# A change to a kernel

A Trainium2 kernel in raw Bass. Each change is traced through the code before it is run; then its result is given, and at the end why.

## The inputs

From the reference program:

~~~python
D_MODEL = 2048
BATCH = 1
SEQ = 256
DEPTH = 2
N_EVEN = (DEPTH + 1) // 2
N_ODD = DEPTH // 2
EPS = 1e-6
ROPE_THETA = 10000.0
Q_BLOCK = 128
A_HEADS = 8
A_HALF_DIM = 64
A_V_DIM = 2 * A_HALF_DIM
A_WIDTH = A_HEADS * A_V_DIM
B_HEADS = 8
B_HEAD_DIM = 128
B_WIDTH = B_HEADS * B_HEAD_DIM
AB_IN = 3 * A_WIDTH + 3 * B_WIDTH
AB_OUT = A_WIDTH + B_WIDTH
C_Q_HEADS = 32
C_KV_HEADS = 4
C_HEAD_DIM = 64
WINDOW = 128
C_KV_WIDTH = C_KV_HEADS * C_HEAD_DIM
C_OUT = C_Q_HEADS * C_HEAD_DIM
C_IN = C_OUT + 2 * C_KV_WIDTH
D_FF = 4 * D_MODEL
kernel_name = 'hybrid_diffattn_stickbreak_swa_sink_trunk'
_drawn_inputs = setup_inputs
def setup_inputs(seed: int = 0) -> dict:
    key = jax.random.key(seed)
    ks = jax.random.split(key, 16)
    f32 = jnp.float32
    def nrm(k, shape, scale):
        return jax.random.normal(k, shape, f32) * scale
    return {
        'x': nrm(ks[0], (BATCH, SEQ, D_MODEL), 1.0),
        'positions': jnp.tile(jnp.arange(SEQ, dtype=jnp.int32)[None, :], (BATCH, 1)),
        'norm_mix': 1.0 + nrm(ks[1], (DEPTH, D_MODEL), 0.02),
        'norm_mlp': 1.0 + nrm(ks[2], (DEPTH, D_MODEL), 0.02),
        'norm_final': 1.0 + nrm(ks[3], (D_MODEL,), 0.02),
        'w_in_ab': nrm(ks[4], (N_EVEN, D_MODEL, AB_IN), D_MODEL ** -0.5),
        'w_out_ab': nrm(ks[5], (N_EVEN, AB_OUT, D_MODEL), AB_OUT ** -0.5),
        'lambda_q1': nrm(ks[6], (N_EVEN, A_HALF_DIM), 0.1),
        'lambda_k1': nrm(ks[7], (N_EVEN, A_HALF_DIM), 0.1),
        'lambda_q2': nrm(ks[8], (N_EVEN, A_HALF_DIM), 0.1),
        'lambda_k2': nrm(ks[9], (N_EVEN, A_HALF_DIM), 0.1),
        'diff_subln': 1.0 + nrm(ks[10], (N_EVEN, A_V_DIM), 0.02),
        'w_in_c': nrm(ks[11], (N_ODD, D_MODEL, C_IN), D_MODEL ** -0.5),
        'w_out_c': nrm(ks[12], (N_ODD, C_OUT, D_MODEL), C_OUT ** -0.5),
        'sinks': nrm(ks[13], (N_ODD, C_Q_HEADS), 1.0),
        'w_up': nrm(ks[14], (DEPTH, D_MODEL, D_FF), D_MODEL ** -0.5),
        'w_down': nrm(ks[15], (DEPTH, D_FF, D_MODEL), D_FF ** -0.5),
    }
def setup_inputs(seed=0):
    import zlib
    import numpy as np
    out = dict(_drawn_inputs(seed))
    spreads = {}
    factors = {'norm_final': 2.947,
     'lambda_q1': 4.097,
     'lambda_k2': 8.0,
     'diff_subln': 4.701,
     'sinks': 3.525}
    for name, (base, spread) in spreads.items():
        noise = np.random.default_rng([zlib.crc32(name.encode()), seed]).standard_normal(out[name].shape)
        drawn = base * np.exp(spread * noise) if base else spread * noise
        out[name] = __import__('jax').numpy.asarray(drawn.astype(out[name].dtype))
    for name, factor in factors.items():
        out[name] = (out[name] * factor).astype(out[name].dtype)
    return out
~~~

## The kernel

This version passes the check below. Parts that the changes do not touch are left out, as marked.

~~~python
from contextlib import ExitStack
import numpy as np
import concourse.bass as bass
from concourse import mybir
F32 = mybir.dt.float32
F32R = mybir.dt.float32r
I32 = mybir.dt.int32
ALU = mybir.AluOpType
ACT = mybir.ActivationFunctionType
AX_X = mybir.AxisListType.X
P = 128
D = 2048
S = 256
TB = S // P
KT = D // P
STEPS = 8
SK = KT // STEPS
LOADS = 4
LK = KT // LOADS
RING = 4
W = 512
WA = 384
NC = D // W
D_FF = 4 * D
SUPER = D_FF // D
HEADS_A, HEADS_B = 8, 8
HEADS = HEADS_A + HEADS_B
GROUPS, PAIRS = 4, 4
DH = 64
EPS = 1e-6
NEG = -1e30
LAM_INIT = 0.8 - 0.6
SCALE_A = DH ** -0.5
# ... lines 34 to 37 left out
U_C = U_MLP0 + 2 * NC * SUPER
U_OC = U_C + 1 + GROUPS
U_MLP1 = U_OC + NC
U_END = U_MLP1 + 2 * NC * SUPER
# ... lines 42 to 46 left out
T_C = T_X2 + NC
T_X3 = T_C + GROUPS
# ... lines 49 to 54 stand in the diff
        def sb(name, shape, dt=F32):
            return ctx.enter_context(nc.sbuf_tensor(name, shape, dt))
        def sem(name):
            return ctx.enter_context(nc.semaphore(name))
        x_sb = sb("x_sb", [P, TB, D])
        X_hi, X_lo = sb("X_hi", [P, KT, S], F32R), sb("X_lo", [P, KT, S], F32R)
        Y_hi, Y_lo = sb("Y_hi", [P, KT, S], F32R), sb("Y_lo", [P, KT, S], F32R)
        raw = sb("raw", [P, LOADS, LK * W])
        w_hi = sb("w_hi", [P, RING, SK * W], F32R)
        w_lo = sb("w_lo", [P, RING, SK * W], F32R)
        ident = sb("ident", [P, P])
        band = sb("band", [P, 3 * P])
        full = sb("full", [P, 3 * P])
        strict = sb("strict", [P, 3 * P])
        strict01 = sb("strict01", [P, P])
        neg_tri = sb("neg_tri", [P, P])
        neg_one = sb("neg_one", [P, P])
        norm_g = sb("norm_g", [P, 4, KT])
        lam_in = sb("lam_in", [P, 4, DH])
        lam = sb("lam", [P, 8])
        subln_s = sb("subln_s", [P, 2])
        sink_in = sb("sink_in", [P, 2 * GROUPS * PAIRS])
        sink8 = sb("sink8", [P, GROUPS * PAIRS, 4])
        half_pow = sb("half_pow", [P, 2])
        pos_i = sb("pos_i", [P, TB], I32)
        pos_f = sb("pos_f", [P, TB])
        inv_freq = sb("inv_freq", [P, DH // 2])
        ang = sb("ang", [P, TB, DH // 2])
        turns_i = sb("turns_i", [P, TB, DH // 2], I32)
        turns_f = sb("turns_f", [P, TB, DH // 2])
        cos = sb("cos", [P, TB, DH // 2])
        sin = sb("sin", [P, TB, DH // 2])
        nsin = sb("nsin", [P, TB, DH // 2])
        ss = sb("ss", [P, 5, TB, NC])
        ms = sb("ms", [P, 5, TB])
        rstd = sb("rstd", [P, 5, TB])
        junk = sb("junk", [P, TB, W])
        junk2 = sb("junk2", [P, TB, P])
        proj = sb("proj", [P, 2, TB * W])
        rot = sb("rot", [P, TB * W])
        rot2 = sb("rot2", [P, TB * W])
# ... lines 96 to 104 left out
        krot = sb("krot", [P, TB, GROUPS * DH])
# ... lines 106 to 112 stand in the diff
        d_c = [small[:, 28 + 4 * i:32 + 4 * i] for i in range(2)]
# ... lines 114 to 118 left out
        def qkv(par):
            return proj[:, par, 0:TB * WA].rearrange("p (t c) -> p t c", t=TB)
# ... lines 121 to 127 stand in the diff
        w_landed = [sem(f"w_landed{j}") for j in range(LOADS)]
        hi_ready, lo_ready = sem("hi_ready"), sem("lo_ready")
        steps_done = sem("steps_done")
        proj_ready = sem("proj_ready")
        x_added = sem("x_added")
        relu_ready = sem("relu_ready")
        hid_ready = sem("hid_ready")
        turned = sem("turned")
        turn_hi, turn_lo = sem("turn_hi"), sem("turn_lo")
        squared = sem("squared")
        stat_v, stat_ready = sem("stat_v"), sem("stat_ready")
        rope_cos = sem("rope_cos")
        rope_sin = sem("rope_sin")
        rope_ready = sem("rope_ready")
        v_ready, k_ready = sem("v_ready"), sem("k_ready")
        qkT_done, qkT_ready = sem("qkT_done"), sem("qkT_ready")
# ... lines 144 to 148 left out
        pv_done, o_ready = sem("pv_done"), sem("o_ready")
        oss_ready, ors_ready, on_ready = sem("oss_ready"), sem("ors_ready"), sem("on_ready")
        oT_done, y_hi, y_lo = sem("oT_done"), sem("y_hi"), sem("y_lo")
        soft_part, soft_done = sem("soft_part"), sem("soft_done")
        sp_part, sp_ready, zm_ready = sem("sp_part"), sem("sp_ready"), sem("zm_ready")
        w_done, wm_ready, wexp_done = sem("w_done"), sem("wm_ready"), sem("wexp_done")
        c_scores, c_max, c_m, c_d = sem("c_scores"), sem("c_max"), sem("c_m"), sem("c_d")
# ... lines 156 to 162 stand in the diff
            def load(src, first, U, wd, wait):
                for j in range(LOADS):
# ... lines 165 to 181 stand in the diff
                load(w_oab, 4 * i, U_OAB + i, W, True)
            with sp_.Fori(0, 2 * NC * SUPER) as i:
                load(w_mlp, 4 * i, U_MLP0 + i, W, True)
            with sp_.Fori(0, 1 + GROUPS) as i:
# ... lines 186 to 199 stand in the diff
                tiles = k if tiles is None else tiles
                pe.wait_ge(lo_ready, 8 * U + k + 1)
# ... lines 202 to 403 left out
            def hooks_ab(k, par, diff, old, stick, first_stick):
# ... lines 405 to 412 left out
                if diff is not None and k == 3:
                    diff_scores(diff, first=isinstance(diff, int) and diff == 0)
                if stick is not None and k == 4:
# ... lines 416 to 422 stand in the diff
            unit_ab(0, 0, first=True)
# ... lines 424 to 434 left out
            for n in range(NC):
                U, par = U_OAB + n, n % 2
                for k in range(STEPS):
                    step(U, k, par, Ys, W, (y_lo, 2 * k + 2) if n == 0 else None,
                         (proj_ready, U - 1) if n < 2 else (x_added, n - 1))
                    if n == 0:
# ... lines 441 to 452 stand in the diff
                        if n == NC:
                            inputs = (turn_lo, 2 * (T_h + NC * s) + k + 1)
                        if n in (0, 1):
                            free = (x_added, a - 1 + n)
                        elif n < NC + 2:
                            free = (relu_ready, r + n - 1)
                        else:
                            free = (x_added, a + n - NC - 1)
                        step(U, k, par, Xs if up else Ys, W, inputs, free)
                        if n == 0 and first and k == 2:
                            turn(T_in + NC - 1, x_added, a, x_sb[:, :, (NC - 1) * W:NC * W])
                        if 1 <= n <= NC and k == 3:
                            turn(T_h + NC * s + n - 1, hid_ready, r + n, wide((n - 1) % 2))
# ... lines 466 to 476 stand in the diff
                    step(U, k, 0, Xs, W, (turn_lo, 2 * T_X2 + k + 1) if first else None, free)
# ... lines 478 to 502 left out
        def _(act):
# ... lines 504 to 525 left out
            def squares(i, c, ready, value):
                act.wait_ge(ready, value)
                if i or c:
                    act.wait_ge(squared, NC * i + c)
                for t in range(TB):
                    last = act.activation(junk[:, t, :], x_sb[:, t, c * W:(c + 1) * W], ACT.Square,
                                          accum_out=ss[:, i, t, c:c + 1])
                last.then_inc(squared, 1)
            def evacuate(U, par, dst, wd, func, i, done):
                act.wait_ge(steps_done, 8 * U + 8)
                for t in range(TB):
# ... lines 537 to 554 stand in the diff
                    if not isinstance(old, int) or old > 0:
                        act.wait_ge(on_ready, old)
                    act.activation(o_sb[:, :], ps[7][:, 0:S], ACT.Copy).then_inc(o_ready, 1)
                if diff is not None and k == 2:
                    act.wait_ge(qkT_done, diff + 1)
# ... lines 560 to 575 left out
                if stick is not None and k == 2:
# ... lines 577 to 584 left out
                    act.activation(sp_a, sp_a, ACT.Exp, scale=-1.0).then_inc(soft_part, 1)
                    act.wait_ge(soft_part, 2 * j + 2)
                    act.activation(sp_a, sp_a, ACT.Ln, bias=1.0).then_inc(soft_done, 1)
                if stick is not None and k == 4:
                    act.wait_ge(wm_ready, stick - HEADS_A + 1)
                    act.wait_ge(pv_done, stick)
                    act.activation(wT, wm, ACT.Exp).then_inc(wexp_done, 1)
# ... lines 592 to 598 stand in the diff
                    act.wait_ge(pT_done, diff + 1)
# ... lines 600 to 619 stand in the diff
            unit_ab(3, 1, diff=2, old=1)
            with act.Fori(2, HEADS_A // 2) as i:
# ... lines 622 to 630 left out
            for n in range(NC):
                U = U_OAB + n
# ... lines 633 to 640 left out
            def mlp(s, U0, T_in, T_h, adds, relus, norm, first, last, very_last):
                a, r = adds + NC * s, relus + NC * s
# ... lines 643 to 648 stand in the diff
                            squares(norm, NC - 1, x_added, a)
                        if n == 0 and first and k == 3:
                            turn_high(T_in + NC - 1, 4 * (NC - 1), X_hi, norm)
                        if 1 <= n <= NC and k == 4:
                            turn_high(T_h + NC * s + n - 1, 4 * (n - 1), Y_hi)
                        if n > NC and (last or very_last) and k == 1:
# ... lines 655 to 665 stand in the diff
                    mlp(s, U0, T_in, T_h, adds, relus, norm, False, False, False)
# ... lines 667 to 683 left out
            def win_slot(k, g, old):
# ... lines 685 to 688 left out
                if k == 2:
                    act.wait_ge(qkT_done, HEADS + 1 + g)
                    act.activation(kT[:, :], ps[6][:, 0:S], ACT.Copy)
                    for b in range(2):
                        last_ = act.activation(qkT[:, b * 2 * S:(b + 1) * 2 * S], ps[(3, 7)[b]][:, :], ACT.Copy)
                    last_.then_inc(qkT_ready, 1)
                if k >= 5:
                    evac_pT(g, k - 5)
                if k >= 4:
# ... lines 698 to 703 stand in the diff
                    if first and k == 3:
# ... lines 705 to 715 stand in the diff
            with act.Fori(1, GROUPS - 1) as g:
                unit_c(U_C + 2 + g, wide(0), (g, g - 1))
            g = GROUPS - 1
            for n in range(NC):
                U = U_OC + n
                for k in range(STEPS):
# ... lines 722 to 728 left out
                    if n >= 2:
                        for c in ((0, 1) if n == 2 else (2,)):
                            if k == (0, 2, 2)[c]:
# ... lines 732 to 738 stand in the diff
                if k >= STEPS:
                    U, k = U + 1, k - STEPS
                dve.wait_ge(hi_ready, 8 * U + k + 1)
                dve.tensor_tensor(w_lo[:, k % RING, 0:SK * wd],
                                  raw[:, k // 2, (k % 2) * SK * wd:(k % 2 + 1) * SK * wd],
                                  w_hi[:, k % RING, 0:SK * wd].bitcast(F32), ALU.subtract).then_inc(lo_ready, 1)
            def turn_low(n, kt0, A, g=None):
                A_hi, A_lo = A
                for b in range(2):
                    dve.wait_ge(turn_hi, 2 * n + b + 1)
                    if g is None:
                        at = some(kt0 + 2 * b, 2)
                        last = dve.tensor_tensor(A_lo[:, at, :], ps[4 + b][:, :].rearrange("p (a b) -> p a b", a=2),
                                                 A_hi[:, at, :].bitcast(F32), ALU.subtract)
                    else:
                        for q in range(2):
                            kt = kt0 + 2 * b + q
                            last = dve.scalar_tensor_tensor(out=A_lo[:, kt, :], in0=ps[4 + b][:, q * S:(q + 1) * S],
# ... lines 757 to 760 left out
            def add(U, par, n, before, steps=STEPS):
                dve.wait_ge(steps_done, 8 * U + steps)
                if not isinstance(before, int) or before >= NC:
                    dve.wait_ge(x_added, before - NC + 1)
                for t in range(TB):
                    xc = x_sb[:, t, n * W:(n + 1) * W]
                    last = dve.tensor_tensor(xc, ps[2 * par + t][:, :], xc, ALU.add)
                last.then_inc(x_added, 1)
            def stat(i):
                dve.wait_ge(squared, NC * (i + 1))
# ... lines 771 to 821 stand in the diff
                                  cos[:, :, None, :].to_broadcast([P, TB, 2 * groups, DH // 2]),
                                  ALU.mult).then_inc(rope_cos, 1)
            def rope_sum(n, dst, tmp):
                dve.wait_ge(rope_cos, n + 1)
                dve.wait_ge(rope_sin, 2 * n + 2)
                dve.tensor_tensor(dst, dst, tmp, ALU.add).then_inc(rope_ready, 1)
# ... lines 828 to 836 left out
            def slot_ab(k, par, diff=None, old=None, stick=None, first_stick=False):
# ... lines 838 to 864 left out
                if stick is not None and k == 4:
                    dve.wait_ge(w_done, stick - HEADS_A + 1)
                    if not first_stick:
                        dve.wait_ge(wexp_done, stick - HEADS_A)
# ... lines 869 to 875 stand in the diff
                            c = 2 * m + q
                            last = dve.tensor_tensor_reduce(out=sc[:, 0, m, r], in0=ps[5 + m][:, r], in1=full[:, r],
                                                            scale=1.0, scalar=-3.0e38, op0=ALU.add, op1=ALU.max,
                                                            accum_out=mx[:, c:c + 1])
# ... lines 880 to 890 left out
                if diff is not None and k == 5:
# ... lines 892 to 903 left out
                    dve.scalar_tensor_tensor(out=p_sb[:, P:3 * P], in0=sc[:, 0, 1, P:3 * P], scalar=rs[:, 3:4],
                                             in1=p_sb[:, P:3 * P], op0=ALU.mult, op1=ALU.add).then_inc(p_ready, 1)
                if old is not None and k == 4:
                    dve.wait_ge(y_hi, old + 1)
# ... lines 908 to 927 stand in the diff
            unit_ab(2, 0, diff=1, old=0)
# ... lines 929 to 935 left out
                unit_ab(u, None, stick=u - 1)
# ... lines 937 to 948 stand in the diff
                         low=(T_X1 + n - 1, 4 * (n - 1), Xs, 1) if n > 0 else None)
            def mlp(s, U0, T_in, T_h, adds, norm, first, last, very_last):
                a = adds + NC * s
# ... lines 952 to 959 stand in the diff
                            turn_low(T_in + NC - 1, 4 * (NC - 1), Xs, norm)
                        if 1 <= n <= NC and k == 4:
# ... lines 962 to 969 stand in the diff
                    mlp(s, U0, T_in, T_h, adds, norm, False, False, False)
# ... lines 971 to 1063 left out
            added = NC + NC * SUPER
            g = GROUPS - 1
# ... lines 1066 to 1071 stand in the diff
                        if k == 6:
                            evac_pT(g, 1)
# ... lines 1074 to 1087 left out
                            add(U, 0, 0, added, 6)
                    if n >= 2:
# ... lines 1090 to 1115 stand in the diff
            for b in (0, 2):
                cols = slice(b * P, (b + 1) * P)
                keep(band[:, cols], ALU.is_ge, NEG, 1, -1)
                keep(full[:, cols], ALU.is_ge, NEG, 1, -1)
# ... lines 1120 to 1127 stand in the diff
            def rope(n, src, tmp, groups):
# ... lines 1129 to 1178 left out
            def shift(g, j):
                n = PAIRS * g + j
                pool.wait_ge(c_m, n + 1)
                for q, r in ((0, slice(0, P)), (1, slice(P, 3 * P))):
                    v = sc[:, j % 2, :, r]
                    m = M_c[j % 2].rearrange("p (e q) -> p e q", q=2)[:, :, q:q + 1]
                    last = pool.tensor_tensor(v, v, m.to_broadcast([P, 2, r.stop - r.start]), ALU.subtract)
# ... lines 1186 to 1193 left out
            rsqrt(3)
# ... lines 1195 to 1201 stand in the diff
    import concourse.bacc as bacc
# ... lines 1203 to 1209 left out
    w_in_ab, w_in_c, positions = np.asarray(w_in_ab)[0], np.asarray(w_in_c)[0], np.asarray(positions)
# ... lines 1211 to 1215 left out
    mlp = np.concatenate([up, down], axis=2).reshape(-1, D, W)
# ... lines 1217 to 1241 left out
~~~

## The check

Each version is built for the chip and then run in the instruction-level simulator with its race detector on. The run must end, and the outputs must be finite and agree with the reference within bounds. A version can fail by a data race, a semaphore race, a deadlock, NaN or inf, wrong values, a read of memory that it has not written, or a refusal by the build. The simulator fills memory that was never written with NaN and refuses most reads of bytes that still belong to an earlier tile.

## Change 1, to the kernel above

~~~diff
--- before.py
+++ after.py
@@ -49,6 +49,8 @@
 T_H1 = T_X3 + NC
 def some(start, size):
     return slice(start, start + size) if isinstance(start, int) else bass.ds(start, size)
+def stick_pv_at(head):
+    return 5 if isinstance(head, int) and head == HEADS - 1 else 6
 def trunk_kernel(nc, x, positions, norm_t, norm_final, w_ab, w_oab, w_mlp, w_c, w_oc,
                  lambdas, subln, sinks, out):
     with ExitStack() as ctx:
@@ -106,7 +108,7 @@
         k_cur = sb("k_cur", [P, TB, 2, DH])
         v_cur = sb("v_cur", [P, TB, DH + 1])
         ps = [ctx.enter_context(nc.psum_tensor(f"bank{i}", [P, W], F32)) for i in range(8)]
-        final_g = raw[:, 0, :]
+        final_g = [rot[:, :], rot2[:, :]]
         mx, negm, sums, rs = (small[:, 4 * i:4 * i + 4] for i in range(4))
         oss, ors = small[:, 16:18], small[:, 18:20]
         M_c = [small[:, 20 + 4 * i:24 + 4 * i] for i in range(2)]
@@ -121,7 +123,9 @@
         def wide(par):
             return proj[:, par, :].rearrange("p (t c) -> p t c", t=TB)
         consts = sem("consts")
+        pos_landed = sem("pos_landed")
         smalls = sem("smalls")
+        g_landed = sem("g_landed")
         x_landed = [sem(f"x_landed{c}") for c in range(NC)]
         made_part, made = sem("made_part"), sem("made")
         trig_v, trig_a, trig = sem("trig_v"), sem("trig_a"), sem("trig")
@@ -156,7 +160,9 @@
         c_sub, c_exp = sem("c_sub"), sem("c_exp")
         c_pT, c_pT_a, c_pT_v = sem("c_pT"), sem("c_pT_a"), sem("c_pT_v")
         c_pv, c_den, c_on = sem("c_pv"), sem("c_den"), sem("c_on")
-        fin, stored = sem("fin"), sem("stored")
+        times_done = sem("times_done")
+        block_done = sem("block_done")
+        fin_a, fin_v, stored = sem("fin_a"), sem("fin_v"), sem("stored")
         block = ctx.enter_context(nc.Block())
         @block.sync
         def _(sp_):
@@ -165,17 +171,16 @@
                     if wait:
                         sp_.wait_ge(lo_ready, 8 * U - 6 + 2 * j)
                     sp_.dma_start(raw[:, j, 0:LK * wd], src[first + j]).then_inc(w_landed[j], 16)
+            sp_.dma_start(pos_i[:, :], positions).then_inc(pos_landed, 16)
             sp_.dma_start(norm_g[:, :, :], norm_t).then_inc(consts, 16)
             for c in range(NC):
                 sp_.dma_start(x_sb[:, :, c * W:(c + 1) * W],
                               x.rearrange("(t p) d -> p t d", p=P)[:, :, c * W:(c + 1) * W]).then_inc(x_landed[c], 16)
-                if c > 0:
-                    sp_.dma_start(raw[:, c - 1, 0:LK * WA], w_ab[c - 1]).then_inc(w_landed[c - 1], 16)
-            sp_.dma_start(raw[:, NC - 1, 0:LK * WA], w_ab[NC - 1]).then_inc(w_landed[NC - 1], 16)
-            sp_.dma_start(pos_i[:, :], positions).then_inc(smalls, 16)
-            sp_.dma_start(lam_in[:, :, :].rearrange("p a b -> p (a b)"), lambdas).then_inc(smalls, 16)
-            sp_.dma_start(subln_s[:, 0:1], subln).then_inc(smalls, 16)
-            sp_.dma_start(sink_in[:, :], sinks).then_inc(smalls, 16)
+                sp_.dma_start(raw[:, c, 0:LK * WA], w_ab[c]).then_inc(w_landed[c], 16)
+                if c == NC - 2:
+                    sp_.dma_start(lam_in[:, :, :].rearrange("p a b -> p (a b)"), lambdas).then_inc(smalls, 16)
+                    sp_.dma_start(subln_s[:, 0:1], subln).then_inc(smalls, 16)
+                    sp_.dma_start(sink_in[:, :], sinks).then_inc(smalls, 16)
             with sp_.Fori(1, HEADS) as i:
                 load(w_ab, 4 * i, i, WA, True)
             with sp_.Fori(0, NC) as i:
@@ -186,14 +191,17 @@
                 load(w_c, 4 * i, U_C + i, W, True)
             with sp_.Fori(0, NC) as i:
                 load(w_oc, 4 * i, U_OC + i, W, True)
+            sp_.wait_ge(qkT_done, HEADS + GROUPS)
+            for h in range(2):
+                sp_.dma_start(final_g[h], norm_final[:, h * D // 2:(h + 1) * D // 2]).then_inc(g_landed, 16)
             with sp_.Fori(0, 2 * NC * SUPER) as i:
                 load(w_mlp, 4 * (2 * NC * SUPER) + 4 * i, U_MLP1 + i, W, True)
-            sp_.wait_ge(lo_ready, 8 * U_END - 6)
-            sp_.dma_start(final_g, norm_final).then_inc(w_landed[0], 16)
-            for c in range(TB):
-                sp_.wait_ge(fin, c + 1)
-                sp_.dma_start(out.rearrange("(t p) d -> p t d", p=P)[:, c, :], x_sb[:, c, :]).then_inc(stored, 16)
-            sp_.wait_ge(stored, 16 * TB)
+            for t in range(TB):
+                for ready, h in ((fin_a, 0), (fin_v, 1)):
+                    cols = slice(h * D // 2, (h + 1) * D // 2)
+                    sp_.wait_ge(ready, t + 1)
+                    sp_.dma_start(out[t * P:(t + 1) * P, cols], x_sb[:, t, cols]).then_inc(stored, 16)
+            sp_.wait_ge(stored, 16 * 2 * TB)
         @block.tensor
         def _(pe):
             def step(U, k, par, A, wd, inputs=None, free=None, tiles=None):
@@ -416,7 +424,7 @@
                     stick_sum(stick, first_stick)
                 if old is not None and k == 4:
                     diff_oT(old)
-                if stick is not None and k == 6:
+                if stick is not None and k == stick_pv_at(stick):
                     stick_pv(stick, 1 - par, first_stick)
                 if diff is not None and k == 7:
                     diff_pT(diff, first=isinstance(diff, int) and diff == 0)
@@ -441,12 +449,31 @@
                         hooks_ab(k, par, None, None, HEADS - 1, False)
                     elif k == 2:
                         turn(T_X1 + n - 1, x_added, n, x_sb[:, :, (n - 1) * W:n * W])
-            def mlp(s, U0, T_in, T_h, adds, relus, first, last):
+            def last_steps(U):
+                for t in range(TB):
+                    for k in range(STEPS - RING, STEPS):
+                        if t == 0:
+                            pe.wait_ge(lo_ready, 8 * U + k + 1)
+                        for q in range(SK):
+                            kt = SK * k + q
+                            rh = w_hi[:, k % RING, q * W:(q + 1) * W]
+                            rl = w_lo[:, k % RING, q * W:(q + 1) * W]
+                            cols = slice(t * P, (t + 1) * P)
+                            pe.matmul(ps[2 + t][:, :], Y_lo[:, kt, cols], rh, start=False, stop=False)
+                            pe.matmul(ps[2 + t][:, :], Y_hi[:, kt, cols], rl, start=False, stop=False)
+                            prod = pe.matmul(ps[2 + t][:, :], Y_hi[:, kt, cols], rh,
+                                             start=False, stop=(kt == KT - 1))
+                        if t == TB - 1:
+                            prod.then_inc(steps_done, 1)
+                    if t == 0:
+                        prod.then_inc(block_done, 1)
+            def mlp(s, U0, T_in, T_h, adds, relus, first, last, very_last=False):
                 a, r = adds + NC * s, relus + NC * s
                 for n in range(2 * NC):
                     U, par = U0 + 2 * NC * s + n, n % 2
                     up = n < NC
-                    for k in range(STEPS):
+                    final = very_last and n == 2 * NC - 1
+                    for k in range(STEPS - RING if final else STEPS):
                         inputs = None
                         if n == 0 and first:
                             inputs = (turn_lo, 2 * T_in + k + 1)
@@ -466,11 +493,13 @@
                         if n > NC and last and k == 2:
                             turn(T_h + NC * SUPER + n - NC - 1, x_added, a + n - NC,
                                  x_sb[:, :, (n - NC - 1) * W:(n - NC) * W])
+                    if final:
+                        last_steps(U)
             def mlps(U0, T_in, T_h, adds, relus, turns_after):
                 mlp(0, U0, T_in, T_h, adds, relus, True, False)
                 with pe.Fori(1, SUPER - 1) as s:
                     mlp(s, U0, T_in, T_h, adds, relus, False, False)
-                mlp(SUPER - 1, U0, T_in, T_h, adds, relus, False, turns_after)
+                mlp(SUPER - 1, U0, T_in, T_h, adds, relus, False, turns_after, not turns_after)
             mlps(U_MLP0, T_X1, T_H0, NC, 0, True)
             def unit_c(U, hooks, free, first=False):
                 for k in range(STEPS):
@@ -537,18 +566,15 @@
                     last = act.activation(dst[:, t, 0:wd], ps[2 * par + t][:, 0:wd], func,
                                           scale=rstd[:, i, t:t + 1])
                 last.then_inc(done, 1)
+            act.preload_act_table_set("trig_and_small")
+            act.wait_ge(trig_v, 9)
+            act.activation(cos[:, :, :], ang[:, :, :], ACT.Sin, scale=0.5)
+            act.activation(sin[:, :, :], ang[:, :, :], ACT.Sin)
+            act.activation(nsin[:, :, :], ang[:, :, :], ACT.Sin, scale=-1.0).then_inc(trig_a, 1)
             act.wait_ge(consts, 16)
             turn_high(T_X0, 0, X_hi, 0)
             for k in range(RING):
                 split(0, k, WA)
-            def angles():
-                act.wait_ge(trig_v, 9)
-                act.activation(cos[:, :, :], ang[:, :, :], ACT.Sin, scale=0.5)
-                act.activation(sin[:, :, :], ang[:, :, :], ACT.Sin)
-                act.activation(nsin[:, :, :], ang[:, :, :], ACT.Sin, scale=-1.0).then_inc(trig_a, 1)
-                act.preload_act_table_set("natural_log_exp_and_others")
-                act.wait_ge(trig_v, 12)
-                act.activation(lam[:, 2:4], lam[:, 0:2], ACT.Exp).then_inc(trig_a, 1)
             def slot_ab(k, diff=None, old=None, stick=None, first_stick=False):
                 if old is not None and k == 0:
                     act.wait_ge(pv_done, old + 1)
@@ -592,7 +618,7 @@
                 if old is not None and k == 4:
                     act.wait_ge(oT_done, old + 1)
                     act.activation(Y_hi[:, old, :], ps[4][:, 0:S], ACT.Copy, scale=subln_s[:, 1:2]).then_inc(y_hi, 1)
-                if stick is not None and k == 6:
+                if stick is not None and k == stick_pv_at(stick):
                     act.wait_ge(pv_done, stick + 1)
                     act.activation(Y_hi[:, stick, :], ps[7][:, 0:S], ACT.Copy).then_inc(y_hi, 1)
                 if diff is not None and k == 7:
@@ -600,20 +626,23 @@
                     act.activation(pT[:, 0, :], ps[7][:, 0:3 * P], ACT.Copy).then_inc(pT_ready, 1)
             def unit_ab(U, par, wd_next=WA, **heads):
                 for k in range(STEPS):
+                    if k == STEPS - 1:
+                        if isinstance(U, int) and U == 0:
+                            act.wait_ge(stat_ready, 1)
+                        if not isinstance(U, int) or U >= 2:
+                            act.wait_ge(pv_done, U - 1)
+                        evacuate(U, par, qkv(par), WA, ACT.Copy, 0, proj_ready)
                     split(U, k + RING, WA if k + RING < STEPS else wd_next)
                     if isinstance(U, int) and U == 0:
                         if k in (0, 2, 4):
                             turn_high(T_X0 + k // 2 + 1, 4 * (k // 2 + 1), X_hi, 0)
-                        if k == 1:
-                            angles()
-                        if k >= 4:
-                            squares(0, k - 4, x_landed[k - 4], 16)
+                        if 3 <= k <= 6:
+                            squares(0, k - 3, x_landed[k - 3], 16)
+                        if k == 5:
+                            act.preload_act_table_set("natural_log_exp_and_others")
+                            act.wait_ge(trig_v, 12)
+                            act.activation(lam[:, 2:4], lam[:, 0:2], ACT.Exp).then_inc(trig_a, 1)
                     slot_ab(k, **heads)
-                if isinstance(U, int) and U == 0:
-                    act.wait_ge(stat_ready, 1)
-                if not isinstance(U, int) or U >= 2:
-                    act.wait_ge(pv_done, U - 1)
-                evacuate(U, par, qkv(par), WA, ACT.Copy, 0, proj_ready)
             unit_ab(0, 0)
             unit_ab(1, 1, diff=0)
             unit_ab(2, 0, diff=1, old=0)
@@ -643,6 +672,11 @@
                 for n in range(2 * NC):
                     U, par = U0 + 2 * NC * s + n, n % 2
                     for k in range(STEPS):
+                        if k == STEPS - 1 and n < NC:
+                            if n == 0 and first:
+                                act.wait_ge(stat_ready, norm + 1)
+                            act.wait_ge(turned, 2 * (T_h + NC * s + n - 1))
+                            evacuate(U, par, wide(n % 2), W, ACT.Relu, norm, relu_ready)
                         if not (very_last and n == 2 * NC - 1 and k + RING >= STEPS):
                             split(U, k + RING, W)
                         if n == 0 and first and k == 1:
@@ -655,11 +689,6 @@
                             squares(norm + 1, n - NC - 1, x_added, a + n - NC)
                         if n > NC and last and k == 3:
                             turn_high(T_h + NC * SUPER + n - NC - 1, 4 * (n - NC - 1), X_hi, norm + 1)
-                    if n < NC:
-                        if n == 0 and first:
-                            act.wait_ge(stat_ready, norm + 1)
-                        act.wait_ge(turned, 2 * (T_h + NC * s + n - 1))
-                        evacuate(U, par, wide(n % 2), W, ACT.Relu, norm, relu_ready)
             def mlps(U0, T_in, T_h, adds, relus, norm, final):
                 mlp(0, U0, T_in, T_h, adds, relus, norm, True, False, False)
                 with act.Fori(1, SUPER - 1) as s:
@@ -698,6 +727,12 @@
                     exps(g, k - 4)
             def unit_c(U, dst, hooks, first=False):
                 for k in range(STEPS):
+                    if k == STEPS - 1:
+                        if first:
+                            act.wait_ge(stat_ready, 3)
+                        else:
+                            act.wait_ge(rope_ready, U - U_C + HEADS_A)
+                        evacuate(U, 0, dst, W, ACT.Copy, 2, proj_ready)
                     split(U, k + RING, W)
                     if first and k == 1:
                         squares(2, NC - 1, x_added, NC + NC * SUPER)
@@ -705,11 +740,6 @@
                         turn_high(T_X2 + NC - 1, 4 * (NC - 1), X_hi, 2)
                     if hooks is not None:
                         win_slot(k, *hooks)
-                if first:
-                    act.wait_ge(stat_ready, 3)
-                else:
-                    act.wait_ge(rope_ready, U - U_C + HEADS_A)
-                evacuate(U, 0, dst, W, ACT.Copy, 2, proj_ready)
             unit_c(U_C, kv[:, :, :], None, first=True)
             unit_c(U_C + 1, wide(0), None)
             unit_c(U_C + 2, wide(0), (0, None))
@@ -732,7 +762,15 @@
                                 squares(3, c, x_added, NC + NC * SUPER + c + 1)
                                 turn_high(T_X3 + c, 4 * c, X_hi, 3)
             mlps(U_MLP1, T_X3, T_H1, 2 * NC + NC * SUPER, NC * SUPER, 3, True)
-            squares(4, NC - 1, x_added, 2 * NC + 2 * NC * SUPER)
+            for t in range(TB):
+                act.wait_ge(x_added, 2 * (NC + NC * SUPER) + t)
+                act.wait_ge(squared, NC * 5 - 1 + t)
+                act.activation(junk[:, t, :], x_sb[:, t, (NC - 1) * W:D], ACT.Square,
+                               accum_out=ss[:, 4, t, NC - 1:NC]).then_inc(squared, 1)
+                act.wait_ge(stat_ready, 5 + t)
+                act.wait_ge(times_done, 2)
+                act.activation(x_sb[:, t, 0:D // 2], x_sb[:, t, 0:D // 2], ACT.Copy,
+                               scale=rstd[:, 4, t:t + 1]).then_inc(fin_a, 1)
         @block.vector
         def _(dve):
             def split(U, k, wd):
@@ -771,51 +809,57 @@
                 dve.tensor_reduce(ms[:, i, :], ss[:, i, :, :], AX_X, ALU.add).then_inc(stat_v, 1)
                 dve.wait_ge(stat_v, 2 * i + 1)
                 dve.tensor_scalar(ms[:, i, :], ms[:, i, :], 1.0 / D, EPS, ALU.mult, ALU.add).then_inc(stat_v, 1)
+            dve.wait_ge(made, 2)
+            dve.wait_ge(pos_landed, 16)
+            dve.tensor_copy(pos_f[:, :], pos_i[:, :]).then_inc(trig_v, 1)
+            dve.wait_ge(trig_v, 1)
+            for t in range(TB):
+                dve.tensor_scalar(ang[:, t, :], inv_freq[:, :], pos_f[:, t:t + 1], None, ALU.mult).then_inc(trig_v, 1)
+            dve.wait_ge(trig_v, 3)
+            flat = "p t c -> p (t c)"
+            a2, i2, f2 = (v[:, :, :].rearrange(flat) for v in (ang, turns_i, turns_f))
+            dve.tensor_scalar(i2, a2, 1.0 / (2.0 * np.pi), None, ALU.mult).then_inc(trig_v, 1)
+            dve.wait_ge(trig_v, 4)
+            dve.tensor_copy(f2, i2).then_inc(trig_v, 1)
+            parts = [6.28125]
+            parts.append(float(np.float32(np.round((2 * np.pi - parts[0]) * 2 ** 21) / 2 ** 21)))
+            parts.append(float(np.float32(2 * np.pi - parts[0] - parts[1])))
+            for j, part in enumerate(parts):
+                dve.wait_ge(trig_v, 5 + j)
+                dve.scalar_tensor_tensor(out=a2, in0=f2, scalar=-part, in1=a2,
+                                         op0=ALU.mult, op1=ALU.add).then_inc(trig_v, 1)
+            dve.wait_ge(trig_v, 8)
+            lim = 3.1415925
+            dve.tensor_scalar(a2, a2, -lim, lim, ALU.max, ALU.min).then_inc(trig_v, 1)
             dve.wait_ge(consts, 16)
             turn_low(T_X0, 0, (X_hi, X_lo), 0)
             for k in range(RING):
                 split(0, k, WA)
-            def angles():
-                dve.wait_ge(made, 1)
-                dve.wait_ge(smalls, 64)
-                dve.tensor_copy(pos_f[:, :], pos_i[:, :]).then_inc(trig_v, 1)
-                dve.wait_ge(trig_v, 1)
-                for t in range(TB):
-                    dve.tensor_scalar(ang[:, t, :], inv_freq[:, :], pos_f[:, t:t + 1], None, ALU.mult).then_inc(trig_v, 1)
-                dve.wait_ge(trig_v, 3)
-                flat = "p t c -> p (t c)"
-                a2, i2, f2 = (v[:, :, :].rearrange(flat) for v in (ang, turns_i, turns_f))
-                dve.tensor_scalar(i2, a2, 1.0 / (2.0 * np.pi), None, ALU.mult).then_inc(trig_v, 1)
-                dve.wait_ge(trig_v, 4)
-                dve.tensor_copy(f2, i2).then_inc(trig_v, 1)
-                parts = [6.28125]
-                parts.append(float(np.float32(np.round((2 * np.pi - parts[0]) * 2 ** 21) / 2 ** 21)))
-                parts.append(float(np.float32(2 * np.pi - parts[0] - parts[1])))
-                for j, part in enumerate(parts):
-                    dve.wait_ge(trig_v, 5 + j)
-                    dve.scalar_tensor_tensor(out=a2, in0=f2, scalar=-part, in1=a2,
-                                             op0=ALU.mult, op1=ALU.add).then_inc(trig_v, 1)
-                dve.wait_ge(trig_v, 8)
-                lim = 3.1415925
-                dve.tensor_scalar(a2, a2, -lim, lim, ALU.max, ALU.min).then_inc(trig_v, 1)
-                for j in range(2):
-                    dve.tensor_tensor_reduce(out=junk2[:, j, 0:DH], in0=lam_in[:, 2 * j, :], in1=lam_in[:, 2 * j + 1, :],
-                                             scale=1.0, scalar=0.0, op0=ALU.mult, op1=ALU.add,
-                                             accum_out=lam[:, j:j + 1]).then_inc(trig_v, 1)
-                dve.tensor_scalar(subln_s[:, 1:2], subln_s[:, 0:1], 1.0 - LAM_INIT, None, ALU.mult).then_inc(trig_v, 1)
-                for q in range(2):
-                    dve.tensor_scalar(sink8[:, :, :].rearrange("p n (e q) -> p (n e) q", q=2)[:, :, q], sink_in[:, :],
-                                      1.0 / SCALE_A, None, ALU.mult).then_inc(trig_v, 1)
-                dve.wait_ge(trig_a, 1)
-                c2 = cos[:, :, :].rearrange(flat)
-                dve.tensor_tensor(c2, c2, c2, ALU.mult).then_inc(trig_v, 1)
-                dve.wait_ge(trig_v, 15)
-                dve.tensor_scalar(c2, c2, -2.0, 1.0, ALU.mult, ALU.add).then_inc(trig, 1)
-                dve.wait_ge(trig_a, 2)
-                dve.tensor_tensor(lam[:, 4:5], lam[:, 3:4], lam[:, 2:3], ALU.subtract).then_inc(trig_v, 1)
-                dve.wait_ge(trig_v, 16)
-                dve.tensor_scalar(lam[:, 5:6], lam[:, 4:5], LAM_INIT, None, ALU.subtract).then_inc(trig_v, 1)
-                dve.wait_ge(trig_v, 17)
+            def small_tables(k):
+                if k == 1:
+                    dve.wait_ge(trig_a, 1)
+                    c2 = cos[:, :, :].rearrange(flat)
+                    dve.tensor_tensor(c2, c2, c2, ALU.mult).then_inc(trig_v, 1)
+                    dve.wait_ge(trig_v, 10)
+                    dve.tensor_scalar(c2, c2, -2.0, 1.0, ALU.mult, ALU.add).then_inc(trig, 1)
+                if k == 3:
+                    dve.wait_ge(smalls, 48)
+                    for j in range(2):
+                        dve.tensor_tensor_reduce(out=junk2[:, j, 0:DH], in0=lam_in[:, 2 * j, :],
+                                                 in1=lam_in[:, 2 * j + 1, :], scale=1.0, scalar=0.0,
+                                                 op0=ALU.mult, op1=ALU.add,
+                                                 accum_out=lam[:, j:j + 1]).then_inc(trig_v, 1)
+                    dve.tensor_scalar(subln_s[:, 1:2], subln_s[:, 0:1], 1.0 - LAM_INIT, None,
+                                      ALU.mult).then_inc(trig_v, 1)
+                    for q in range(2):
+                        dve.tensor_scalar(sink8[:, :, :].rearrange("p n (e q) -> p (n e) q", q=2)[:, :, q],
+                                          sink_in[:, :], 1.0 / SCALE_A, None, ALU.mult).then_inc(trig_v, 1)
+                if k == 6:
+                    dve.wait_ge(trig_a, 2)
+                    dve.tensor_tensor(lam[:, 4:5], lam[:, 3:4], lam[:, 2:3], ALU.subtract).then_inc(trig_v, 1)
+                    dve.wait_ge(trig_v, 16)
+                    dve.tensor_scalar(lam[:, 5:6], lam[:, 4:5], LAM_INIT, None, ALU.subtract).then_inc(trig_v, 1)
+                    dve.wait_ge(trig_v, 17)
             def rope_x(n, src, dst, groups):
                 blocks = "p t (g d) -> p t g d"
                 dve.tensor_tensor(dst.rearrange(blocks, d=DH // 2), src.rearrange(blocks, d=DH // 2),
@@ -869,7 +913,7 @@
                     dve.wait_ge(zm_ready, stick - HEADS_A + 1)
                     dve.tensor_tensor(wm, ps[6][:, 0:3 * P], zm, ALU.add).then_inc(wm_ready, 1)
                 if diff is not None and k == 3:
-                    dve.wait_ge(made, 1)
+                    dve.wait_ge(made, 3)
                     dve.wait_ge(scores_done, diff + 1)
                     for m in range(2):
                         for q, r in ((0, slice(0, P)), (1, slice(P, 3 * P))):
@@ -908,20 +952,19 @@
                     dve.scalar_tensor_tensor(out=Y_lo[:, old, :], in0=ps[4][:, 0:S], scalar=subln_s[:, 1:2],
                                              in1=Y_hi[:, old, :].bitcast(F32), op0=ALU.mult,
                                              op1=ALU.subtract).then_inc(y_lo, 1)
-                if stick is not None and k == 6:
+                if stick is not None and k == stick_pv_at(stick):
                     dve.wait_ge(y_hi, stick + 1)
                     dve.tensor_tensor(Y_lo[:, stick, :], ps[7][:, 0:S], Y_hi[:, stick, :].bitcast(F32),
                                       ALU.subtract).then_inc(y_lo, 1)
             def unit_ab(U, par, wd_next=WA, **heads):
                 for k in range(STEPS):
+                    if isinstance(U, int) and U == 0 and k == 7:
+                        stat(0)
                     split(U, k + RING, WA if k + RING < STEPS else wd_next)
                     if isinstance(U, int) and U == 0:
                         if k in (0, 2, 4):
                             turn_low(T_X0 + k // 2 + 1, 4 * (k // 2 + 1), (X_hi, X_lo), 0)
-                        if k == 1:
-                            angles()
-                        if k == 7:
-                            stat(0)
+                        small_tables(k)
                     slot_ab(k, par, **heads)
             unit_ab(0, 0)
             unit_ab(1, 1, diff=0)
@@ -937,12 +980,13 @@
             unit_ab(HEADS - 1, None, wd_next=W, stick=HEADS - 2)
             def unit_out(U, par, n, before, heads=None, low=None, low_k=3):
                 for k in range(STEPS):
+                    if k == STEPS - 1:
+                        add(U, par, n, before)
                     split(U, k + RING, W)
                     if heads is not None:
                         slot_ab(k, None, **heads)
                     if low is not None and k == low_k:
                         turn_low(*low)
-                add(U, par, n, before)
             Xs, Ys = (X_hi, X_lo), (Y_hi, Y_lo)
             for n in range(NC):
                 unit_out(U_OAB + n, n % 2, n, n, heads=dict(stick=HEADS - 1) if n == 0 else None,
@@ -952,8 +996,12 @@
                 for n in range(2 * NC):
                     U, par = U0 + 2 * NC * s + n, n % 2
                     for k in range(STEPS):
+                        if k == STEPS - 1 and n >= NC and not (very_last and n == 2 * NC - 1):
+                            add(U, par, n - NC, a + n - NC)
                         if not (very_last and n == 2 * NC - 1 and k + RING >= STEPS):
                             split(U, k + RING, W)
+                        if very_last and n > NC and k == 3:
+                            times_g(n - NC - 1)
                         if n == 0 and first and k == 2:
                             stat(norm)
                         if n == 0 and first and k == 3:
@@ -962,8 +1010,13 @@
                             turn_low(T_h + NC * s + n - 1, 4 * (n - 1), Ys)
                         if n > NC and last and k == 3:
                             turn_low(T_h + NC * SUPER + n - NC - 1, 4 * (n - NC - 1), Xs, norm + 1)
-                    if n >= NC:
-                        add(U, par, n - NC, a + n - NC)
+            def times_g(c):
+                dve.wait_ge(g_landed, 32)
+                dve.wait_ge(squared, NC * 4 + c + 1)
+                for t in range(TB):
+                    xc = x_sb[:, t, c * W:(c + 1) * W]
+                    last_ = dve.tensor_tensor(xc, xc, final_g[c // 2][:, c % 2 * W:(c % 2 + 1) * W], ALU.mult)
+                last_.then_inc(times_done, 1)
             def mlps(U0, T_in, T_h, adds, norm, final):
                 mlp(0, U0, T_in, T_h, adds, norm, True, False, False)
                 with dve.Fori(1, SUPER - 1) as s:
@@ -1066,6 +1119,8 @@
             for n in range(NC):
                 U = U_OC + n
                 for k in range(STEPS):
+                    if n >= 1 and k == STEPS - 1:
+                        add(U, n % 2, n, added + n)
                     split(U, k + RING, W)
                     if n == 0:
                         win_slot(k, g, g - 1)
@@ -1090,26 +1145,41 @@
                         for c in ((0, 1) if n == 2 else (2,)):
                             if k == (0, 2, 2)[c]:
                                 turn_low(T_X3 + c, 4 * c, Xs, 3)
-                if n >= 1:
-                    add(U, n % 2, n, added + n)
             mlps(U_MLP1, T_X3, T_H1, added + NC, 3, True)
-            stat(4)
-            dve.wait_ge(stat_ready, 5)
-            dve.wait_ge(w_landed[0], 16 * U_END + 16)
+            last_c = slice((NC - 1) * W, D)
             for t in range(TB):
-                dve.scalar_tensor_tensor(out=x_sb[:, t, :], in0=x_sb[:, t, :], scalar=rstd[:, 4, t:t + 1],
-                                         in1=final_g, op0=ALU.mult, op1=ALU.mult).then_inc(fin, 1)
+                dve.wait_ge((block_done, steps_done)[t], (1, 8 * U_END)[t])
+                if t == 0:
+                    dve.wait_ge(x_added, 2 * (NC + NC * SUPER) - NC)
+                xc = x_sb[:, t, last_c]
+                dve.tensor_tensor(xc, ps[2 + t][:, :], xc, ALU.add).then_inc(x_added, 1)
+                dve.wait_ge(squared, NC * 5 + t)
+                dve.tensor_reduce(ms[:, 4, t:t + 1], ss[:, 4, t, :], AX_X, ALU.add).then_inc(stat_v, 1)
+                dve.wait_ge(stat_v, 9 + 2 * t)
+                dve.tensor_scalar(ms[:, 4, t:t + 1], ms[:, 4, t:t + 1], 1.0 / D, EPS, ALU.mult, ALU.add).then_inc(stat_v, 1)
+                dve.wait_ge(stat_ready, 5 + t)
+                if t == 0:
+                    dve.wait_ge(times_done, NC - 1)
+                xc2 = x_sb[:, t, D // 2:last_c.start]
+                dve.tensor_scalar(xc2, xc2, rstd[:, 4, t:t + 1], None, ALU.mult)
+                dve.scalar_tensor_tensor(out=xc, in0=xc, scalar=rstd[:, 4, t:t + 1],
+                                         in1=final_g[1][:, W:2 * W], op0=ALU.mult, op1=ALU.mult).then_inc(fin_v, 1)
         @block.gpsimd
         def _(pool):
-            zeros = [ident, band, full, strict]
-            fills = [(t, 0.0) for t in zeros] + [(strict01, 1.0), (neg_tri, -1.0), (neg_one, -1.0), (half_pow, -0.5)]
+            pool.memset(ident[:, :], 0.0).then_inc(made_part, 1)
+            pool.wait_ge(made_part, 1)
+            pool.affine_select(out=ident[:, :], in_=ident[:, :], compare_op=ALU.not_equal, fill=1.0, base=0,
+                               pattern=[[-1, P]], channel_multiplier=1).then_inc(made, 1)
+            for f in range(DH // 2):
+                freq = np.float32(10000.0) ** np.float32(-2.0 * f / DH)
+                last = pool.memset(inv_freq[:, f:f + 1], float(freq))
+            last.then_inc(made, 1)
+            fills = [(t, 0.0) for t in (band, full, strict)]
+            fills += [(strict01, 1.0), (neg_tri, -1.0), (neg_one, -1.0), (half_pow, -0.5)]
             for t, v in fills:
                 pool.memset(t[:, :], v).then_inc(made_part, 1)
             pool.memset(v_cur[:, :, :], 1.0).then_inc(made_part, 1)
-            for f in range(DH // 2):
-                freq = np.float32(10000.0) ** np.float32(-2.0 * f / DH)
-                pool.memset(inv_freq[:, f:f + 1], float(freq)).then_inc(made_part, 1)
-            pool.wait_ge(made_part, len(fills) + 1 + DH // 2)
+            pool.wait_ge(made_part, len(fills) + 2)
             def keep(view, op, fill, down, along):
                 return pool.affine_select(out=view, in_=view, compare_op=op, fill=fill, base=0,
                                           pattern=[[along, P]], channel_multiplier=down)
@@ -1120,8 +1190,7 @@
                 keep(strict[:, cols], ALU.is_gt, NEG, -1, 1)
             keep(band[:, P:2 * P], ALU.is_gt, NEG, -1, 1)
             keep(strict01[:, :], ALU.is_gt, 0.0, -1, 1)
-            keep(neg_tri[:, :], ALU.is_ge, 0.0, 1, -1)
-            keep(ident[:, :], ALU.not_equal, 1.0, 1, -1).then_inc(made, 1)
+            keep(neg_tri[:, :], ALU.is_ge, 0.0, 1, -1).then_inc(made, 1)
             def rsqrt(i):
                 pool.wait_ge(stat_v, 2 * i + 2)
                 pool.tensor_tensor(rstd[:, i, :], ms[:, i, :], half_pow[:, :], ALU.pow).then_inc(stat_ready, 1)
@@ -1195,7 +1264,10 @@
             with pool.Fori(NC * SUPER // 2, NC * SUPER) as i:
                 square(2 * i, 0)
                 square(2 * i + 1, 1)
-            rsqrt(4)
+            for t in range(TB):
+                pool.wait_ge(stat_v, 10 + 2 * t)
+                pool.tensor_tensor(rstd[:, 4, t:t + 1], ms[:, 4, t:t + 1], half_pow[:, t:t + 1],
+                                   ALU.pow).then_inc(stat_ready, 1)
 def kernel(x, positions, norm_mix, norm_mlp, norm_final, w_in_ab, w_out_ab,
            lambda_q1, lambda_k1, lambda_q2, lambda_k2, diff_subln,
            w_in_c, w_out_c, sinks, w_up, w_down):
~~~

### Trace

1. Inventory, in diff order.
- `stick_pv_at`: 5 for head 15 as an int, else 6.
- `final_g` becomes views of `rot` and `rot2`, 1024 columns each.
- New semaphores: `pos_landed`, `g_landed`, `times_done`, `block_done`, `fin_a`, `fin_v`; `fin` goes.
- SP: positions first, `smalls` gets three DMAs, gain loads follow a `qkT_done` wait, stores are four pieces.
- PE: `last_steps` on `ps[2]`, `ps[3]`.
- ACT: Sin first; `squares` at k 3 to 6; `evacuate` moved before the k=7 `split`; tail per row block.
- DVE: angles first, `small_tables(k)`, `stat(0)` and `add` moved before the k=7 `split`, `times_g`, new tail.
- Pool: `ident`, `inv_freq`, then masks, with `made` reaching 3; tail `pow` per t.

2. Pool start. `made_part` gets ident 1, seven fills, and `v_cur` 1, which is 9. The wait is `len(fills) + 2` = 9. `made`: ident select 1, last `inv_freq` memset 2, last mask select 3. Only the last of 32 memsets increments. Per the Trainium skill's TensorE page, GPSIMD is strict FIFO per Q7 core, and per its GPSIMD page an instruction completes when all eight cores are done, so the last one covers the earlier ones. DVE waits `made` 2 before `inv_freq` and 3 before `full`. `half_pow` is filled before any `rsqrt`, under the 9 wait. PE's own `made` wait is in left-out lines; `ident` is now the first thing `made` covers, so a wait of 1 still suffices. Does `neg_tri` on PE lack an order? Stick heads start after head 0's `p_ready`, which follows DVE's wait for 3.

3. `trig_v`. Copy 1, two angles 3, turns 4, back 5, three reductions 8, clamp 9. ACT waits 9. At k=1 the cosine square gives 10, and the wait is 10. At k=3, two reduces give 11 and 12, `subln_s` 13, `sink8` 15. ACT waits 12 before Exp of `lam[:, 0:2]`, correct. At k=6, 16 and 17 match their waits. `smalls` totals 48 and the wait is 48. Cycle? DVE k=6 waits `trig_a` 2 from ACT k=5, which waits 12 from DVE k=3. None.

4. Activation sets. Copy and Square run after `preload_act_table_set("trig_and_small")`, with Square at k 3 to 5 before the next preload. Each set carries cheap filler functions, per the Trainium skill's ScalarE page, but the page does not list this set's contents. By that page, a back-end pass puts a load before any activation needing one. No failure follows from the printed lines.

5. SP start. `w_ab[c]` lands in `raw[:, c]` with `w_landed[c]` for c = 0 to 3, the same four loads, so the counts 16 per load are unchanged.

6. `stat(0)` before `split` at k=7: it waits `squared` 4, produced by ACT at k=6 (`squares(0, 3)`). ACT at k=7 waits `stat_ready` 1, from Pool after `stat_v` 2. ACT reached k=7 without anything from DVE's k=7. It closes.

7. Moved `evacuate` and `add`. Could waiting for `steps_done` 8U+8 earlier stall the PE? PE step 7 of U needs `lo_ready` 8U+8, made by the splits at k=3. Ring slot 3 serves both step 7 and step 11, so overwriting it at `split(U, 11)` already requires step 7 to be finished. Only the other waits are new ahead of it.
- `pv_done` U-1: unit 2 waits 1, met at k=0 by old=0; unit 8 waits 7 (old=6); unit 10 waits 9, the head of unit 9.
- `turned` 2(T_h+4s+n-1): for n=2, turns through n-2, issued in unit n-1 at k=3.
- `stat_ready` norm+1: ACT squares at k=1, DVE `stat` at k=2.
- `rope_ready` U-U_C+8: unit U_C+2 waits 10. Its k=2 wait on `qkT_done` 17 concerns group 0, whose rotated Q must already exist. Unit U_C+1 waits 9 for the K rotation; the DVE's place for it is in left-out lines, so this stays open without evidence of a fault.

8. Slot 7 work after `evacuate`: the `pT` copy reads `ps[7]`, the projection reads banks 0 to 3, and they share nothing. A PE hook at k up to 6 could not have depended on ACT's slot 7, since that already came behind the step-7 ring dependence.

9. Head 15 at k=5. PE, ACT and DVE all use the same helper with the int HEADS-1. ACT makes `wexp_done` at k=4 and PE consumes it at k=5. `y_lo` reaches 16 before PE step 7, which waits 2·7+2 = 16. The loop heads give 6 on all three.

10. Gain buffers. `rot` is TB·W = 1024 columns, equal to D/2. ACT's last `qkT_done` wait is HEADS+1+3 = 20, and SP waits 20. The PE read of `rot` follows `rope_ready`, itself after the sum that reads the temporary. Is that SP wait a cycle? All U_OC loads are issued by then, and MLP1's weights are needed only later. Whether another name aliases `rot` is in left-out lines. `g_landed` totals 32, and `times_g` waits 32.

11. `times_g` runs at n=5, 6, 7, k=3, with c = 0, 1, 2. `squared` before norm 4 is 16; chunk c brings 17+c, and the wait is 16+c+1. ACT makes it at k=1 of the same unit after `x_added` a+c+1, added at k=7 of unit 4+c. The last super only, so no later add touches these chunks. `times_g` is defined before `mlps` is called.

12. `last_steps`. n=7, par=1, banks 2 and 3; free for it is `x_added` a+2, the add of n=5 on those banks. Steps 0 to 3 start the groups; steps 4 to 7 continue with start=False, first t=0, then t=1. The ring holds steps 4 to 7 in slots 0 to 3, and no split follows because of `k + RING >= STEPS`. `steps_done`: 4 then 4, ending at 8·U_END. DVE reads bank 2 after `block_done` 1 while PE writes bank 3. The PSUM page forbids concurrent engines in one bank and quadrant; these are different banks. Matmuls complete in program order, so one increment covers bank 2.

13. Tail counts. `x_added` before is 39; DVE waits 36, then makes 40 and 41; ACT waits 40+t. `squared` is 19; ACT waits 19+t and makes 20+t; DVE waits 20+t. `stat_v` is 8: DVE makes 9, waits 9, makes 10; then 11, waits 11, makes 12; Pool waits 10 and 12. `stat_ready` 5 and 6 match on both readers.

14. Tail data. ACT scales columns 0 to 1023 after `times_done` 2, chunks 0 and 1. DVE scales chunk 2 after `times_done` 3, and chunk 3 by `rstd` and `final_g[1][:, W:2W]`. Does the in-place write race the Square read? `squared` 20+t closes it, and also orders the DVE's own add. The `xc2` write has no increment, but VectorE is strict FIFO and the next op raises `fin_v`. Stores follow `fin_a`/`fin_v` t+1, totalling 64 as waited.

15. Legality. Pool `pow` works in SBUF on [P,1] views; DVE adds take one PSUM operand. Five more semaphores net, no new tensor.

16. Weighing. No fault is found. The riskiest access is DVE reading `ps[2]` before the unit ends, closed by `prod.then_inc(block_done, 1)`; next is the gain load into `rot`, closed by `sp_.wait_ge(qkT_done, HEADS + GROUPS)`. The unseen K rotation and possible aliases leave some doubt. The forecast is a pass.

Verdict before the run: it passes the check (chance of passing: 82 in 100).

### Result

The version passed the check.

## Why change 1 passed

A near version deadlocked:

~~~text
DeadlockException: Deadlock detected!
simulate(): machine quiescent with 11 timeline(s) still parked — deadlock:
  The program has branches, so an instruction said to be still to come may never run.
  Core 0: DVE is stuck at I-15113 (TensorTensor, kernel.py:1155): steps_done (Sem119) is 744 and must be >= 752. Everything found on this core that adds to it has run; PE I-9417 (Matmult, kernel.py:464) is the last in program order.
  Core 0: SP is stuck at I-367 (DMACopy, kernel.py:203): fin_a (Sem176) is 1 and must be >= 2. ACT I-12354 (Activation, kernel.py:772) would add 1, but comes 3 instructions after I-12350, where ACT is stuck.
[cut]
~~~

From that version to this one:

~~~diff
--- before.py
+++ after.py
@@ -1149,5 +1149,5 @@
             last_c = slice((NC - 1) * W, D)
             for t in range(TB):
-                dve.wait_ge((block_done, steps_done)[t], (1, 8 * (U_END + 1))[t])
+                dve.wait_ge((block_done, steps_done)[t], (1, 8 * U_END)[t])
                 if t == 0:
                     dve.wait_ge(x_added, 2 * (NC + NC * SUPER) - NC)
~~~

The new tail splits the last unit by row block, and its easiest break is the count for the second block. `dve.wait_ge((block_done, steps_done)[t], (1, 8 * U_END)[t])` keeps it right. `U_C` adds 5 units, `U_OC` 4 and `U_MLP1` 32, and the message fixes `U_END` at 93, so `steps_done` ends at 744. In the last unit steps 0 to 3 give four increments and `last_steps` gives four more at t=1, so 744 is reached once bank 3 is finished.

The near version waits for `8 * (U_END + 1)`, which is 752. Its message says `steps_done` is 744, that everything adding to it has run, and that DVE is stuck at the TensorTensor I-15113. Block t=0 got through on `block_done`, which fits `fin_a` standing at 1. ACT I-12350 is likely waiting for the second block's `x_added`, though the uncut text does not name its semaphore; SP is stuck at the store needing `fin_a` 2.

The rule comes from the code and the message: a wait above the total of all increments never ends. Bank 2 is read while PE writes bank 3, and the PSUM page lets different banks be accessed together. The simulator pass alone settles nothing about the chip.

The trace in hindsight. The forecast was right. Steps 12 and 13 decided it: `steps_done` ends at `8 * U_END`, and the tail counts 40 and 41, 20 and 21, 10 and 12 recount correctly. Step 12 gave no value for the total; it is 744, the count on which the near version turned. Steps 2, 7 and 10 rested partly on left-out lines (PE's wait on `made`, the K rotation, aliases of `rot`), and step 4 left the contents of the activation set open. The pass settles these doubts for the checker only; table sets and ordering on the chip were not run.

To carry over. When a change splits a final unit by row block and gives each block its own wait, add up every increment to that semaphore over the whole program and compare the total with the last wait. Check also that the block read early lies in another PSUM bank than the one still being written.
